# Attention layer: work units re-split between prologue, hand-scheduled loop and tail; operand splits of the branch output moved earlier, with more of the output projection inside the manual block

A Trainium2 kernel in Tile, reviewed for correctness before it was run.

## The reference

~~~python
import jax, jax.numpy as jnp
from jax import lax
import numpy as np
D_MODEL = 2048
BATCH = 1
SEQ = 256
DEPTH = 2
GRID_W = 64
CTX_LEN = 256
N_MIXERS = 3
EXPAND = 2
D_BRANCH = EXPAND * D_MODEL
FNET_GROUPS = 16
FNET_GROUP_DIM = D_BRANCH // FNET_GROUPS
ATTN_HEAD_DIM = 64
ATTN_Q_HEADS = D_BRANCH // ATTN_HEAD_DIM
ATTN_KV_HEADS = 8
ATTN_GROUP = ATTN_Q_HEADS // ATTN_KV_HEADS
WINDOW = 128
ATTN_BLOCK = 128
ROPE_BASE = 10000.0
GMLP_CHUNK = 128
GMLP_GROUPS = 16
GMLP_GROUP_DIM = D_BRANCH // GMLP_GROUPS
EPS = 1e-6
NEG_INF = -1e30
kernel_name = 'hybrid_fnet_swa_gmlp_prefix_dit'
def _rmsnorm(x, g):
    x32 = x.astype(jnp.float32)
    y = x32 * lax.rsqrt(jnp.mean(x32 * x32, axis=-1, keepdims=True) + EPS)
    return (y * g.astype(jnp.float32)).astype(x.dtype)
def _layernorm(x, g, b):
    x32 = x.astype(jnp.float32)
    mu = jnp.mean(x32, axis=-1, keepdims=True)
    var = jnp.mean(jnp.square(x32 - mu), axis=-1, keepdims=True)
    y = (x32 - mu) * lax.rsqrt(var + EPS)
    return (y * g.astype(jnp.float32) + b.astype(jnp.float32)).astype(x.dtype)
def _rope_half(xp, pos):
    nf = xp.shape[-1] // 2
    inv = ROPE_BASE ** (-jnp.arange(nf, dtype=jnp.float32) / nf)
    ang = pos[:, None] * inv[None, :]
    cos = jnp.cos(ang)[None, :, None, :]
    sin = jnp.sin(ang)[None, :, None, :]
    x1, x2 = xp[..., :nf], xp[..., nf:]
    return jnp.concatenate([x1 * cos - x2 * sin, x1 * sin + x2 * cos], axis=-1)
def _axial_rope(x, rows, cols):
    half = x.shape[-1] // 2
    x32 = x.astype(jnp.float32)
    out = jnp.concatenate([_rope_half(x32[..., :half], rows), _rope_half(x32[..., half:], cols)], axis=-1)
    return out.astype(x.dtype)
def _fourier_branch(h, w_in, w_mix):
    b, n, _ = h.shape
    u, z = jnp.split(h @ w_in, 2, axis=-1)
    ug = u.reshape(b, n, FNET_GROUPS, FNET_GROUP_DIM).astype(jnp.float32)
    f = jnp.fft.fft2(ug, axes=(1, 3), norm='ortho').real.astype(h.dtype)
    f = jnp.einsum('bngc,gcd->bngd', f, w_mix).reshape(b, n, D_BRANCH)
    return f * jax.nn.silu(z)
def _gmlp_branch(h, w_in, w_s, b_s, ln_g, ln_b):
    b, n, _ = h.shape
    uv, z = jnp.split(h @ w_in, [2 * D_BRANCH], axis=-1)
    u, v = jnp.split(jax.nn.gelu(uv), 2, axis=-1)
    v = _layernorm(v, ln_g, ln_b)
    vc = v.reshape(b, n // GMLP_CHUNK, GMLP_CHUNK, GMLP_GROUPS, GMLP_GROUP_DIM)
    s = jnp.einsum('gst,bktgc->bksgc', w_s, vc) + b_s.T[:, :, None]
    return u * s.reshape(b, n, D_BRANCH) * jax.nn.silu(z)
def _attend_with_sink(q, k, v, sink, mask=None):
    s = jnp.einsum('bqhgd,bkhd->bhgqk', q, k).astype(jnp.float32) * (ATTN_HEAD_DIM ** -0.5)
    if mask is not None:
        s = jnp.where(mask, s, NEG_INF)
    sk = jnp.broadcast_to(sink.astype(jnp.float32)[None, :, :, None, None], s.shape[:-1] + (1,))
    p = jax.nn.softmax(jnp.concatenate([s, sk], axis=-1), axis=-1)[..., :-1]
    return jnp.einsum('bhgqk,bkhd->bqhgd', p.astype(v.dtype), v)
def _attention_branch(h, hc, w_in, sink, rows, cols, need_ctx):
    b, n, _ = h.shape
    lc = hc.shape[1]
    kvw = ATTN_KV_HEADS * ATTN_HEAD_DIM
    q, k, v, z = jnp.split(h @ w_in, [D_BRANCH, D_BRANCH + kvw, D_BRANCH + 2 * kvw], axis=-1)
    kc, vc = jnp.split(hc @ w_in[:, D_BRANCH:D_BRANCH + 2 * kvw], 2, axis=-1)
    kc = kc.reshape(b, lc, ATTN_KV_HEADS, ATTN_HEAD_DIM)
    vc = vc.reshape(b, lc, ATTN_KV_HEADS, ATTN_HEAD_DIM)
    sink = sink.reshape(ATTN_KV_HEADS, ATTN_GROUP)
    q = _axial_rope(q.reshape(b, n, ATTN_Q_HEADS, ATTN_HEAD_DIM), rows, cols)
    k = _axial_rope(k.reshape(b, n, ATTN_KV_HEADS, ATTN_HEAD_DIM), rows, cols)
    v = v.reshape(b, n, ATTN_KV_HEADS, ATTN_HEAD_DIM)
    nb = n // ATTN_BLOCK
    qb = q.reshape(b, nb, ATTN_BLOCK, ATTN_KV_HEADS, ATTN_GROUP, ATTN_HEAD_DIM)
    def band(t):
        tp = jnp.pad(t, ((0, 0), (ATTN_BLOCK, ATTN_BLOCK), (0, 0), (0, 0)))
        tp = tp.reshape(b, nb + 2, ATTN_BLOCK, ATTN_KV_HEADS, ATTN_HEAD_DIM)
        return jnp.concatenate([tp[:, :-2], tp[:, 1:-1], tp[:, 2:]], axis=2)
    kw, vw = band(k), band(v)
    q_off = jnp.arange(ATTN_BLOCK)
    k_off = jnp.arange(3 * ATTN_BLOCK) - ATTN_BLOCK
    ctx_mask = jnp.ones((ATTN_BLOCK, lc), dtype=bool)
    def block(args):
        qi, ki, vi, blk = args
        qpos = blk * ATTN_BLOCK + q_off
        kpos = blk * ATTN_BLOCK + k_off
        valid = (jnp.abs(qpos[:, None] - kpos[None, :]) <= WINDOW) & ((kpos >= 0) & (kpos < n))[None, :]
        mask = jnp.concatenate([valid, ctx_mask], axis=1)
        keys = jnp.concatenate([ki, kc], axis=1)
        vals = jnp.concatenate([vi, vc], axis=1)
        return _attend_with_sink(qi, keys, vals, sink, mask)
    o = lax.map(block, (jnp.moveaxis(qb, 1, 0), jnp.moveaxis(kw, 1, 0), jnp.moveaxis(vw, 1, 0), jnp.arange(nb)))
    y = jnp.moveaxis(o, 0, 1).reshape(b, n, D_BRANCH) * jax.nn.silu(z)
    if not need_ctx:
        return y, None
    qc = (hc @ w_in[:, :D_BRANCH]).reshape(b, lc, ATTN_KV_HEADS, ATTN_GROUP, ATTN_HEAD_DIM)
    zc = hc @ w_in[:, D_BRANCH + 2 * kvw:]
    oc = _attend_with_sink(qc, kc, vc, sink).reshape(b, lc, D_BRANCH)
    return y, oc * jax.nn.silu(zc)
def setup_inputs(seed: int = 0) -> dict:
    key = jax.random.key(seed)
    ks = jax.random.split(key, 18)
    n_of = [len(range(m, DEPTH, N_MIXERS)) for m in range(N_MIXERS)]
    kvw2 = 2 * ATTN_KV_HEADS * ATTN_HEAD_DIM
    def nrm(k, shape, s):
        return jax.random.normal(k, shape, jnp.float32) * s
    return {
        'x': nrm(ks[0], (BATCH, SEQ, D_MODEL), 1.0),
        'c': nrm(ks[1], (BATCH, D_MODEL), 1.0),
        'ctx': nrm(ks[2], (BATCH, CTX_LEN, D_MODEL), 1.0),
        'c_ctx': nrm(ks[3], (D_MODEL,), 1.0),
        'norm_g': 1.0 + nrm(ks[4], (DEPTH, D_MODEL), 0.02),
        'ada_w': nrm(ks[5], (DEPTH, D_MODEL, 3 * D_MODEL), 0.5 * D_MODEL ** -0.5),
        'ada_b': nrm(ks[6], (DEPTH, 3 * D_MODEL), 0.02),
        'w_out': nrm(ks[7], (DEPTH, D_BRANCH, D_MODEL), D_BRANCH ** -0.5),
        'fnet_w_in': nrm(ks[8], (n_of[0], D_MODEL, 2 * D_BRANCH), D_MODEL ** -0.5),
        'fnet_w_mix': nrm(ks[9], (n_of[0], FNET_GROUPS, FNET_GROUP_DIM, FNET_GROUP_DIM), FNET_GROUP_DIM ** -0.5),
        'attn_w_in': nrm(ks[10], (n_of[1], D_MODEL, 2 * D_BRANCH + kvw2), D_MODEL ** -0.5),
        'attn_sink': nrm(ks[11], (n_of[1], ATTN_Q_HEADS), 0.5),
        'gmlp_w_in': nrm(ks[12], (n_of[2], D_MODEL, 3 * D_BRANCH), D_MODEL ** -0.5),
        'gmlp_w_s': nrm(ks[13], (n_of[2], GMLP_GROUPS, GMLP_CHUNK, GMLP_CHUNK), GMLP_CHUNK ** -0.5),
        'gmlp_b_s': 1.0 + nrm(ks[14], (n_of[2], GMLP_GROUPS, GMLP_CHUNK), 0.02),
        'gmlp_ln_g': 1.0 + nrm(ks[15], (n_of[2], D_BRANCH), 0.02),
        'gmlp_ln_b': nrm(ks[16], (n_of[2], D_BRANCH), 0.02),
        'final_g': 1.0 + nrm(ks[17], (D_MODEL,), 0.02),
    }
def reference(x, c, ctx, c_ctx, norm_g, ada_w, ada_b, w_out, fnet_w_in, fnet_w_mix, attn_w_in, attn_sink,
              gmlp_w_in, gmlp_w_s, gmlp_b_s, gmlp_ln_g, gmlp_ln_b, final_g):
    n = x.shape[1]
    ROWS = n // GRID_W
    rows = jnp.repeat(jnp.arange(ROWS, dtype=jnp.float32), GRID_W)
    cols = jnp.tile(jnp.arange(GRID_W, dtype=jnp.float32), ROWS)
    xc = ctx
    for i in range(DEPTH):
        kind, j = i % N_MIXERS, i // N_MIXERS
        need_ctx = i < DEPTH - 1
        shift, scale, gate = jnp.split((jax.nn.silu(c) @ ada_w[i] + ada_b[i])[:, None, :], 3, axis=-1)
        h = _rmsnorm(x, norm_g[i]) * (1 + scale) + shift
        hc = None
        if need_ctx or kind == 1:
            shift_c, scale_c, gate_c = jnp.split(jax.nn.silu(c_ctx) @ ada_w[i] + ada_b[i], 3)
            hc = _rmsnorm(xc, norm_g[i]) * (1 + scale_c) + shift_c
        if kind == 0:
            y = _fourier_branch(h, fnet_w_in[j], fnet_w_mix[j])
            yc = _fourier_branch(hc, fnet_w_in[j], fnet_w_mix[j]) if need_ctx else None
        elif kind == 1:
            y, yc = _attention_branch(h, hc, attn_w_in[j], attn_sink[j], rows, cols, need_ctx)
        else:
            y = _gmlp_branch(h, gmlp_w_in[j], gmlp_w_s[j], gmlp_b_s[j], gmlp_ln_g[j], gmlp_ln_b[j])
            yc = (_gmlp_branch(hc, gmlp_w_in[j], gmlp_w_s[j], gmlp_b_s[j], gmlp_ln_g[j], gmlp_ln_b[j])
                  if need_ctx else None)
        x = x + gate * (y @ w_out[i])
        if need_ctx:
            xc = xc + gate_c * (yc @ w_out[i])
    return _rmsnorm(x, final_g)
_drawn_inputs = setup_inputs
def setup_inputs(seed=0):
    import zlib
    import numpy as np
    out = dict(_drawn_inputs(seed))
    spreads = {}
    factors = {'ctx': 4.084, 'norm_g': 8.0, 'ada_b': 4.499, 'attn_sink': 8.0, 'final_g': 2.823}
    for name, (base, spread) in spreads.items():
        noise = np.random.default_rng([zlib.crc32(name.encode()), seed]).standard_normal(out[name].shape)
        drawn = base * np.exp(spread * noise) if base else spread * noise
        out[name] = __import__('jax').numpy.asarray(drawn.astype(out[name].dtype))
    for name, factor in factors.items():
        out[name] = (out[name] * factor).astype(out[name].dtype)
    return out
~~~

## The kernel before

This version passed the check below.

Parts that the change does not touch are left out, as marked.

~~~python
from contextlib import ExitStack, nullcontext
import numpy as np
import concourse.bass as bass
import concourse.tile as tile
from concourse import mybir
from concourse._compat import with_exitstack
from concourse.masks import make_identity
F32 = mybir.dt.float32
F32R = mybir.dt.float32r
AF = mybir.ActivationFunctionType
ALU = mybir.AluOpType
AX = mybir.AxisListType
P = 128
D = 2048
KT = D // P
DB = 4096
NB = DB // P
N = 256
G = 16
GD = 256
NE = 6
EPS = 1e-6
@with_exitstack
def tile_dit(ctx: ExitStack, tc: tile.TileContext, a: dict, out: bass.AP):
    nc = tc.nc
    V, S, PE, GP = nc.vector, nc.scalar, nc.tensor, nc.gpsimd
    const = ctx.enter_context(tc.tile_pool(name="const", bufs=1))
    rawp = ctx.enter_context(tc.tile_pool(name="raw", bufs=3))
    wsp = ctx.enter_context(tc.tile_pool(name="ws", bufs=6))
    actp = ctx.enter_context(tc.tile_pool(name="act", bufs=20))
    pp = ctx.enter_context(tc.tile_pool(name="ps", bufs=8, space=bass.MemoryType.PSUM))
    dram = ctx.enter_context(tc.tile_pool(name="dram", bufs=1, space=bass.MemoryType.DRAM))
    def psum():
        return pp.tile([P, 512], F32, tag="ps", name="ps")
    def raw(src, q=None):
        t = rawp.tile([P, D], F32, tag="raw", name="raw")
        n = src.shape[-1]
        last_dma[0] = (q or nc.sync).dma_start(t[:, :n], src).ins
        return t
    last_dma = [None]
    def act(dt=F32):
        return actp.tile([P, 512], dt, tag="act", name="act")
    def cload(name, shape, q=None, pool=const):
        t = pool.tile(shape, F32, tag=name, name=name)
        (q or nc.gpsimd).dma_start(t, a[name])
        return t
    def split(h, l, src):
        S.copy(h, src)
        V.tensor_tensor(l, src, h.bitcast(F32), op=ALU.subtract)
    def ws(name, dt=F32):
        return wsp.tile([P, 1024], dt, tag="ws", name=name)
# ... lines 52 to 63 left out
    epsd = const.tile([P, 1], F32, name="epsd")
# ... lines 65 to 74 left out
    ident = const.tile([P, P], F32, name="ident")
    make_identity(nc, ident)
    ones = const.tile([P, 1], F32, name="ones")
    GP.memset(ones, 1.0)
    mhalf = const.tile([P, 4], F32, name="mhalf")
# ... lines 80 to 85 left out
    gs0 = const.tile([P, KT, 2], F32, name="gs0")
    sh0 = const.tile([P, KT, 2], F32, name="sh0")
    gt0 = const.tile([P, KT, 2], F32, name="gt0")
    gs1 = const.tile([P, KT, 2], F32, name="gs1")
    sh1 = const.tile([P, KT, 2], F32, name="sh1")
    gt1 = const.tile([P, KT, 1], F32, name="gt1")
# ... lines 92 to 95 left out
    root_set = const.tile([P, 1], F32, name="root_set")
    S.activation(root_set, epsd, AF.Sqrt)
    sel = const.tile([P, 2], F32, name="sel")
    V.tensor_reduce(sel, ident.rearrange("p (c s) -> p s c", s=32)[:, 0:2, :], axis=AX.X, op=ALU.add)
    def load_uh(g, kh, ld=raw):
        v = ld(a["wu"][g, kh])[:, : 8 * 2 * 127].rearrange("p (k s c) -> p k s c", k=8, s=2)
        m = wsp.tile([P, 8, 127], F32, tag="ws", name="wm")
# ... lines 103 to 105 left out
    def wf(name, dt=F32):
        return wfp.tile([P, 1024], dt, tag="wf", name=name)
# ... lines 108 to 114 left out
    def raw_u(src):
# ... lines 116 to 118 left out
        t = rawu.tile([P, D], F32, tag="rawu", name="rawu")
# ... lines 120 to 125 left out
    adap = lay0.enter_context(tc.tile_pool(name="ada", bufs=1))
    hxp = lay0.enter_context(tc.tile_pool(name="hx", bufs=14))
    c32 = adap.tile([P, KT, 32], F32, name="c32")
# ... lines 129 to 131 left out
    def hxt(dt=F32):
        return hxp.tile([P, 512], dt, tag="hx", name="hx")
    def h_tile(k):
        return hxt(F32R) if k in outer else act(F32R)
    r_bc = adap.tile([P, 512], F32, name="r_bc")
# ... lines 137 to 140 left out
    sx = sta.enter_context(tc.tile_pool(name="sx", reuse_waits="tile", bufs=1))
    zd = [dram.tile([P, 512], F32, name=f"zd{b}") for b in range(NE)]
    wu0 = []
    with tc.tile_pool(name="st", reuse_waits="tile", bufs=1, side="right") as st, ExitStack() as sts:
        dm = sx.tile([P, 2, N], F32, name="dm")
        ss = st.tile([P, 4, 4], F32, name="ss")
        rr = st.tile([P, 4], F32, name="rr")
        f0 = st.tile([P, KT, 2], F32, name="f0")
        sh16 = st.tile([P, KT, 2], F32, name="sh16")
# ... lines 150 to 152 left out
        def raw_st(src):
            n = ring[0] % ring[1]
            ring[0] += 1
            if n < 3:
                t = rawp.tile([P, D], F32, tag="raw", name="raw")
            elif n < 5:
                t = st.tile([P, D], F32, tag="raw2", name="raw2", bufs=2)
            else:
                t = r3[0].tile([P, D], F32, tag="raw3", name="raw3")
# ... lines 162 to 167 left out
        def ext(dt=F32):
            return extp[0].tile([P, 512], dt, tag="ext", name="ext")
# ... lines 170 to 177 left out
        for t in range(4):
            xn.append(sx.tile([P, D], F32, tag="xn", name="xn", bufs=4))
# ... lines 180 to 188 left out
        def square(t, n=2, b=0):
            w = 2048 // n
            for c, f in enumerate((S, V)):
                dump = wsp.tile([P, 1024], F32, tag="ws", name="dump")[:, 0:w]
# ... lines 193 to 198 left out
        def norm(s, between=lambda: None, under=lambda: None):
            q = slice(2 * s, 2 * s + 2)
            s2 = st.tile([P, 2], F32, name=f"s2{s}")
            with tc.issue_after(rend[0]) if s else nullcontext():
                V.tensor_reduce(s2, ss[:, q, 0 : 2 if s else 4], axis=AX.X, op=ALU.add)
            v, r, t = (st.tile([P, 2], F32, name=f"r{n}{s}") for n in "vrt")
            chain = root(r, v, t, s2, None, between)[1]
            dh = sx.tile([P, 2, N], F32R, name=f"dh{s}")
            dl = sx.tile([P, 2, N], F32R, name=f"dl{s}")
# ... lines 208 to 217 left out
        def xsplit(t, c):
            h, l = (sx.tile([P, 512], F32R, tag=f"xs{j}", name=f"xs{j}", bufs=4) for j in range(2))
# ... lines 220 to 264 left out
        def rows_of(which):
            r = st.tile([P, 512], F32, tag="rows", name="rows")
            S.copy(r, oa.pop(which))
            return r
        def turn():
# ... lines 270 to 276 left out
            mod = st.tile([P, 4, 2], F32, tag="mod", name="mod")
# ... lines 278 to 284 left out
        def z_load(i):
            if i:
                t = [wf("wr"), wf("wr"), (ws if i == 2 else wf)("wr")]
            else:
                t = [sx.tile([P, D], F32, tag="xn", name="xn", bufs=4) for _ in range(2)]
# ... lines 290 to 328 left out
        def hx_prep(k):
# ... lines 330 to 336 left out
            h, l = (x.rearrange("p (s j) -> p s j", s=2) for x in (h, l))
            with tc.issue_after(z_l[min(k + 1, k // 4 * 4 + 3)]):
                for s in range(2):
                    V.scalar_tensor_tensor(f0[:, k, s : s + 1], rawx[i][s][:, kk * N : kk * N + 1], gs0[:, k, s : s + 1], sh16[:, k, s : s + 1], op0=ALU.mult, op1=ALU.add)
                V.tensor_copy(h[:, :, 0], f0[:, k, :])
                V.tensor_tensor(l[:, :, 0], f0[:, k, :], h[:, :, 0].bitcast(F32), op=ALU.subtract)
            hx.append((h, l))
        early, late = range(NE // 2), range(NE // 2, NE)
        square(0, 4, 0)
        square(0, 4, 2)
# ... lines 347 to 408 left out
        wfp = us.enter_context(tc.tile_pool(name="wfp", reuse_waits="tile", bufs=8))
        extp.append(sts.enter_context(tc.tile_pool(name="extp", reuse_waits="tile", bufs=10, side="right")))
        r3.append(sts.enter_context(tc.tile_pool(name="raw3", reuse_waits="tile", bufs=1, side="right")))
        ub = us.enter_context(tc.tile_pool(name="ub", reuse_waits="tile", bufs=1))
        ch = ub.tile([P, 4, P], F32R, name="ch")
        cl = ub.tile([P, 4, P], F32R, name="cl")
        ring[:] = 0, 6
        for i in range(4):
            for j in range(4):
                k = 4 * i + j
                if j == 0:
                    for m in range(4):
                        if k + m:
                            z_x(k + m)
                if i == 3 and j == 2:
                    with tc.issue_after(z_l[k + 1]):
                        wur = [load_uh(0, kh, raw_st) for kh in range(2)]
                hx_prep(k)
                z_step(k, early)
                if rows and j % 2:
                    turn()
                z_step(k, late)
                if k < 11:
                    ada(10 + 2 * k, 11 + 2 * k)
                if j == 1 and i < 3:
                    wr = z_load(i + 1)
                    for m in range(2):
                        x_load(2 * i + 2 + m)
                if i == 2 and j == 2:
                    cst = wsp.tile([P, 4, P], F32, tag="ws", name="cst")
# ... lines 439 to 450 left out
    uc = us.enter_context(tc.tile_pool(name="uc", reuse_waits="tile", bufs=2, side="right"))
    mk = cload("mk", [96, G], pool=adap)
    wsr = wsp.tile([P, 512], F32, tag="ws", name="wsr")
# ... lines 454 to 459 left out
    ua = us.enter_context(tc.tile_pool(name="ua", reuse_waits="tile", bufs=2))
    def load_m(g):
        m = uc.tile([P, 2, GD], F32, tag="m", name="m", bufs=1) if g else wsp.tile([P, 2, GD], F32, tag="ws", name="m")
        (nc.scalar if g else nc.gpsimd).dma_start(m, a["wm"][g])
        mt = wsp.tile([P, 2, GD], F32, tag="ws", name="mt")
        lr = uc.tile([P, 2, GD], F32R, tag="ml", name="ml")
        mh = uc.tile([P, 2, GD], F32R, tag="mh", name="mh")
# ... lines 467 to 477 left out
        pqh = ua.tile([P, 512], F32R, tag="pqh", name="pqh")
        pql = ua.tile([P, 512], F32R, tag="pql", name="pql")
        split(pqh, pql, o)
        sp = ua.tile([96, GD], F32R, tag="sp", name="sp")
# ... lines 482 to 485 left out
    fd = [dram.tile([P, 512], F32, name=f"fd{b}") for b in range(NB)]
    rawu = us.enter_context(tc.tile_pool(name="rawu", reuse_waits="tile", bufs=1))
    up = us.enter_context(tc.tile_pool(name="up", reuse_waits="tile", bufs=2))
    asp = up.tile([96, 2, 130], F32R, name="asp", bufs=1)
    for g in range(G):
        w = load_u(g) if g else wu0
        if g == 0:
            am = []
            for i in range(2):
                mh = up.tile([P, 2, P], F32R, name=f"mh{i}", bufs=1)
                ml = up.tile([P, 2, P], F32R, name=f"ml{i}", bufs=1)
# ... lines 497 to 517 left out
        if g == 0:
            o2 = psum()[0:64, 0:260].rearrange("p (s j) -> p s j", s=2)
            for k in range(KT):
                for x_ in hx[k]:
                    sp_end = PE.matmul(o2, sphl[k // 8][:, k % 8], x_[:, :, 0:130], start=k == 0 and x_ is hx[k][0], stop=k == KT - 1 and x_ is hx[k][1]).ins
            osl = up.tile([32, 2, 130], F32, name="osl", bufs=1)
            S.copy(osl, o2[32:64])
            osp = up.tile([32, 2, 130], F32, name="osp", bufs=1)
# ... lines 526 to 537 left out
        ph = up.tile([127, 2, 130], F32R, tag="aph", name="aph")
        pl = up.tile([127, 2, 130], F32R, tag="apl", name="apl")
        split(ph, pl, oa["p"])
        def mix(g=g, mh=mh, ml=ml, ph=ph, pl=pl, pqh=pqh, pql=pql, sp=sp):
            for db in range(2):
# ... lines 543 to 551 left out
                gsb = up.tile([P, 2, P], F32, tag="gsb", name="gsb")
                S.copy(gsb, gv)
                ft = up.tile([P, 2, N], F32, tag="ft", name="ft")
# ... lines 555 to 568 left out
    def ada_jobs():
        for pieces in ((0,), (1, 2, 3)):
            for kh in range(2):
                cb = adat.tile([P, 2, 1024], F32, tag="cb", name="cb")
# ... lines 573 to 576 left out
                for i in pieces:
                    for fg in range(8):
                        w = raw(a["adw"][i, kh, fg])
                        for f in range(2):
                            wf = w[:, f * 1024 : (f + 1) * 1024]
                            for s in range(2 if i < 3 else 1):
                                V.tensor_tensor_reduce(junk if s == 0 and i < 3 else wf, wf, cb[:, s], 1.0, 0.0, ALU.mult, ALU.add, acc[:, i, kh, fg * 2 + f, s : s + 1])
                        if kh == 1 and fg == 7:
                            ada_done(i)
                        yield
        while True:
            yield
    ada = ada_jobs()
    adat = lay0.enter_context(tc.tile_pool(name="adat", bufs=1))
    junk = adat.tile([P, 1024], F32, name="junk")
    acc = adat.tile([P, 4, 2, KT, 2], F32, name="acc")
    with tc.tile_pool(name="yp", reuse_waits="tile", bufs=32) as ypool:
        ys = []
        for b in range(NB):
            y = ypool.tile([P, 512], F32, tag="y", name="y")
# ... lines 597 to 610 left out
        with tc.tile_pool(name="zp", reuse_waits="tile", bufs=2) as zp:
            def z_out(b, o):
                y = ys[b]
                z = zp.tile([P, 512], F32, tag="z", name="z")
# ... lines 615 to 621 left out
            for kg in range(4):
                wr = rawp.tile([P, D], F32, tag="raw", name="raw")
# ... lines 624 to 641 left out
            for b in range(NE):
                z = zp.tile([P, 512], F32, tag="z", name="z")
                with tc.issue_after(last_dma[0]):
                    nc.sync.dma_start(z, zd[b])
                V.tensor_tensor(ys[b], ys[b], z, op=ALU.mult)
            for b in range(NE + 4, NB):
                w = ws_split(raw(a["wz"][b - 4]))
                with tc.issue_after(last_dma[0]):
# ... lines 650 to 663 left out
        def evac0(k, o):
# ... lines 665 to 672 left out
            if k in (13, 14):
                late.append(t2)
            elif 0 < k < 15:
                V.tensor_tensor(sqs[0], sqs[0], t2, op=ALU.add)
            else:
# ... lines 678 to 686 left out
        for i in range(32):
# ... lines 688 to 700 left out
            if i == 31:
                kv_raw = raw(a["wkv"][0])
                kv_h = wsp.tile([P, 1024], F32R, tag="ws", name="wh")
                kv_l = wsp.tile([P, 1024], F32R, tag="ws", name="wl")
# ... lines 705 to 708 left out
            for j, b in [(j, b) for b in range(8) for j in range(2)] if edge else [(j, b) for j in range(2) for b in range(8)]:
                q = slice(b * P, (b + 1) * P)
                mm3(o[b], w[j][0][:, q], w[j][1][:, q], *yy[i, j], kg + j == 0, kg * 2 + j == NB - 1)
                if kg == 15 and j == 1:
                    evac0(sw * 8 + b, o[b])
    x1d = dram.tile([2, P, D], F32, name="x1d")
    gated = dram.tile([1, D], F32, name="gated")
    vd = dram.tile([8, 32, 16, 64], F32, name="vd")
# ... lines 717 to 728 left out
    gr = const.tile([KT, P], F32, name="gr")
# ... lines 730 to 740 left out
    for i in (1, 0):
        for t in range(4):
            with tc.issue_after(p_end[0]):
                p_end[0] = PE.matmul(o[:, t * 64 : (t + 1) * 64], sqs[i][:, t * P : (t + 1) * P], ones[:, 0:1].broadcast_to([P, 64]), start=i == 1 and t == 0, stop=i == 0 and t == 3).ins
    qr, qv, qt = (const.tile([P, 4], F32, name=f"q{n}") for n in "rvt")
    with tc.issue_after(add_end[0]):
# ... lines 747 to 768 left out
    l1c = ctx.enter_context(tc.tile_pool(name="l1c", reuse_waits="tile", bufs=1))
# ... lines 770 to 772 left out
    nsink = l1c.tile([P, 64], F32, name="nsink")
    V.tensor_scalar(nsink, sink, -1.0, None, op0=ALU.mult)
    def roped(dst, src, tb, pool, tag="rt", eng=V):
        t2 = pool.tile([P, 512], F32, tag=tag, name="rt")
# ... lines 777 to 784 left out
    with tc.tile_pool(name="h1", reuse_waits="tile", bufs=16) as h1p:
        hx1 = []
        kT = []
        with tc.tile_pool(name="kvp", reuse_waits="tile", bufs=2) as kvp:
            hc1 = []
            for k in range(KT):
                hx = h1p.tile([P, 512], F32R, tag="h1", name="h1")
                hc = kvp.tile([P, 512], F32R, tag="h1c", name="h1c", bufs=16)
                t = kvp.tile([P, 512], F32, tag="ht", name="ht")
# ... lines 794 to 798 left out
                if k == 0:
                    hx_first = (hx_end, hx_act)
                    with tc.issue_after(hx_act):
                        while turned:
                            x1_out(*turned.pop(0))
                hx1.append(hx)
# ... lines 805 to 821 left out
            for tb in range(4):
                t = kvp.tile([P, 512], F32, tag="v", name="v", bufs=4)
# ... lines 824 to 826 left out
                t = kvp.tile([P, 512], F32, tag="kr", name="kr", bufs=4)
                if tb < 2:
                    roped(t, o[tb][0], tb, kvp)
                else:
                    S.copy(t, o[tb][0])
                kr.append(t)
            for hp in range(4):
                o = psum()
                for tb in range(4):
                    PE.transpose(o[:, tb * P : (tb + 1) * P], kr[tb][:, hp * P : (hp + 1) * P], ident)
                t = act()
                S.copy(t, o)
                kT.append(t)
        y1 = []
        raw1, fin = [None], []
        oA, curw, kg1, yh = [], [None], [0], []
        with tc.tile_pool(name="ye", reuse_waits="tile", bufs=6) as yep, ExitStack() as ats:
            at = ats.enter_context(tc.tile_pool(name="at", reuse_waits="tile", bufs=2))
            kk_hold = []
            kk, qq, obs, szs = {}, {}, {}, {}
            defer = []
            def w1_next():
                n = kg1[0]
                kg1[0] += 1
                if n % 2 == 0:
                    raw1[0] = raw(a["wo1a"][n // 2])
                return half_split(raw1[0], n % 2)
            def y_split(k):
                if k < 6:
                    t = yep.tile([P, 512], F32R, tag='ye', name='ye')
                elif k < 10:
                    t = act(F32R)
                else:
                    t = (h1p if k < 26 else fin[0]).tile([P, 512], F32R, tag="h1" if k < 26 else "ys", name="ys", bufs=16 if k < 26 else 6)
                split(t[:, 0:N], t[:, N : 2 * N], y1[k // 2][:, (k % 2) * N : (k % 2 + 1) * N])
                yh.append(t)
            def o1_step(k, os_, wh, wl):
                while len(yh) <= min(k + 3, NB - 1) and (len(yh) < 26 or fin):
                    y_split(len(yh))
                for tb in range(2):
                    mm3(os_[tb], yh[k][:, tb * P : (tb + 1) * P], yh[k][:, N + tb * P : N + (tb + 1) * P], wh, wl, k == 0, k == NB - 1)
            now, posts, rests, turns = [-1], [], [], {}
            def prep_kk(hk):
                kkh = at.tile([P, 512], F32R, tag="kkh", name="kkh")
                kkl = at.tile([P, 512], F32R, tag="kkl", name="kkl")
                b = (hk % 2) * 64
                src = kT[hk // 2][b : b + 64, :]
                with tc.issue_after(kk_hold[0]) if hk < 2 else nullcontext():
                    for c in (0, 64):
                        S.copy(kkh[c : c + 64, :], src)
                for c in (0, 64):
                    (GP if hk else V).tensor_tensor(kkl[c : c + 64, :], src, kkh[b : b + 64, :].bitcast(F32), op=ALU.subtract)
                kk[hk] = (kkh, kkl)
            def finish_q(hk, oq):
                qr = []
                for tb in range(2):
                    t = act()
                    if hk == 0:
                        roped(t, oq[tb], tb, actp, "act")
                    else:
                        t0 = act()
                        S.copy(t0, oq[tb])
                        roped(t, t0, tb, actp, "act", GP)
                    qr.append(t)
                if now[0] < 0:
                    prep_kk(hk)
                    for p2 in range(2):
                        defer.append(lambda p2=p2: q_cast(hk, p2, q_turn(p2, qr)))
                else:
                    posts.append((now[0] + 1, lambda: prep_kk(hk)))
                    for p2 in range(2):
                        turns[now[0] + 2 + p2] = lambda p2=p2: (hk, p2, q_turn(p2, qr))
            def q_turn(p2, qr):
                o = psum()
                for pr in range(2):
                    for tb in range(2):
                        c = (p2 * 2 + pr) * P
                        PE.transpose(o[:, (pr * 2 + tb) * P : (pr * 2 + tb + 1) * P], qr[tb][:, c : c + P], ident)
                return o
            def q_cast(hk, p2, o):
                qa = at.tile([P, 512], F32R, tag="qa", name="qa")
                qb = at.tile([P, 512], F32R, tag="qb", name="qb")
                S.copy(qa[0:64, :], o[0:64, :])
                S.copy(qb[64:128, :], o[64:128, :])
                def low():
                    V.tensor_tensor(qa[64:128, :], o[0:64, :], qa[0:64, :].bitcast(F32), op=ALU.subtract)
                    V.tensor_tensor(qb[0:64, :], o[64:128, :], qb[64:128, :].bitcast(F32), op=ALU.subtract)
                qq[hk, p2] = (qa, qb)
                second(low)
            def units():
                order = [("q", 0)]
                for hk in range(8):
                    if hk < 7:
                        order.append(("q", hk + 1))
                    order += [("z", b) for b in range(hk * 4, hk * 4 + 4)]
                for kind, n in order:
                    if kind == "q":
                        oq = []
                        for kg in range(4):
                            for i in range(2):
                                yield kind, n, kg * 2 + i, oq
                    else:
                        oz = []
                        for i in range(2):
                            yield kind, n, i, oz
                for k in range(0, 26, 2):
                    yield "o", k // 2, 0, None
            ulist = list(units())
            raws1 = {}
            pos = [0]
            def prep(u):
                kind, n, i, _ = u
                if kind == "o":
                    if i == 1:
                        return None
                    return w1_next()
                src = (kind, n, i // 2)
                if src not in raws1:
                    raws1[src] = raw(a["wq"][n, i // 2] if kind == "q" else a["wz1"][n])
                return half_split(raws1[src], i % 2)
            ready = {}
            def w_cast(n):
                if n >= len(ulist) or n in ready:
                    return
                kind, b, i, _ = ulist[n]
                if kind == "o":
                    if b % 2 == 0:
                        raw1[0] = raw(a["wo1a"][b // 2])
                    t, i = raw1[0], b % 2
                    kg1[0] = b + 1
                else:
                    src = (kind, b, i // 2)
                    if src not in raws1:
                        raws1[src] = raw(a["wq"][b, i // 2] if kind == "q" else a["wz1"][b])
                    t, i = raws1[src], i % 2
                h = ws("wh", F32R)
                cast[0] = S.copy(h, t[:, i * 1024 : (i + 1) * 1024]).ins
                ready[n] = [h, None, t[:, i * 1024 : (i + 1) * 1024]]
            def w_low(n):
                if n < len(ulist) and ready[n][1] is None:
                    ready[n][1] = ws("wl", F32R)
                    V.tensor_tensor(ready[n][1], ready[n][2], ready[n][0].bitcast(F32), op=ALU.subtract)
            def w_prep(n):
                w_cast(n)
                w_low(n)
            def second(f):
                if now[0] < 0:
                    f()
                else:
                    rests.append((now[0], f))
            def post(f):
                if now[0] < 0:
                    f()
                else:
                    posts.append((now[0] + 1, f))
            def emit_unit():
                if pos[0] >= len(ulist):
                    return
                kind, n, i, o = ulist[pos[0]]
                w = ready.pop(pos[0])[:2]
                if pos[0] == 3:
                    kk_hold.append(cast[0])
                pos[0] += 1
                if kind == "o":
                    if n == 0 and i == 0:
                        oA.extend([psum(), psum()])
                    for i in range(2):
# ... lines 994 to 1018 left out
            def finish_z(n, o):
                if n % 4 == 0:
                    szs[n // 4] = at.tile([P, 4, N], F32, tag="th", name="th", bufs=1)
                th = szs[n // 4][:, n % 4, :]
                zs = at.tile([P, N], F32, tag="zs", name="zs", bufs=3)
                S.copy(zs, o[:, N : 2 * N])
                def total():
                    V.tensor_tensor(zs, o[:, 0:N], zs, op=ALU.add)
                    S.activation(th, zs, AF.Tanh, scale=0.5)
                    rests.append((now[0] + 1, lambda: V.scalar_tensor_tensor(th, th, 1.0, zs, op0=ALU.add, op1=ALU.mult)))
                second(total)
            pts, hds = {}, {}
# ... lines 1031 to 1043 left out
            def s_max(i):
                so = hds[i]
                mx = at.tile([P, 2], F32, tag="mx", name="mx")
                for tb in range(2):
                    V.tensor_tensor_reduce(so[tb], so[tb], mask[:, tb, :], -0.125, nsink[:, i : i + 1], ALU.add, ALU.min, mx[:, tb : tb + 1])
                hds[i] = mx, so
            def s_exp(i):
                mx, so = hds[i]
                pt = at.tile([P, 2, 512], F32, tag="p", name="p")
                sm = at.tile([P, 2], F32, tag="sm", name="sm")
                es = at.tile([P, 2], F32, tag="es", name="es")
# ... lines 1055 to 1060 left out
                V.tensor_tensor(sm, sm, es, op=ALU.add)
                V.reciprocal(sm, sm)
                for tb in range(2):
                    S.activation(pt[:, tb, :], pt[:, tb, :], AF.Copy, scale=sm[:, tb : tb + 1])
                pts[i] = pt
            pall = at.tile([P, 2, 16, 4, 2, 32], F32, tag="pall", name="pall", bufs=1)
            vrep = [None]
            def load_v(hk):
                vrep[0] = at.tile([P, 16, 64], F32, tag="vr", name="vr", bufs=1)
                for b in range(4):
                    nc.gpsimd.dma_start(vrep[0][b * 32 : b * 32 + 32], vd[hk])
            def x_turn(i):
                V.transpose(pall[:, i % 2, :, i // 2 % 4].rearrange("p b t i -> p t b i"), pts.pop(i).rearrange("p t (b j) -> p t b j", j=32))
            def stage_o():
                oo = [psum() for _ in range(4)]
                for b in range(16):
                    for hh in range(2):
                        for g in range(4):
                            q = slice(g * 32, g * 32 + 32)
                            PE.matmul(oo[g][hh * 64 : hh * 64 + 64, 0:N], vrep[0][q, b, :], pall[q, hh, b].rearrange("p k t i -> p (k t i)"), start=b == 0, stop=b == 15)
                return oo
            def emit_y(hk, oo):
                th = szs.pop(hk)
                for p2 in range(2):
                    y1.append(act())
                    for g in range(4):
                        dst, z = (x.rearrange("p k (t g i) -> p k t g i", t=2, g=4)[:, :, :, g, :] for x in (y1[-1].rearrange("p (k n) -> p k n", k=2), th[:, p2 * 2 : p2 * 2 + 2]))
                        src = oo[g][:, p2 * P : (p2 + 1) * P].rearrange("p (k t i) -> p k t i", k=2, t=2)
                        V.scalar_tensor_tensor(dst, src, 0.5, z, op0=ALU.mult, op1=ALU.mult)
            for i in range(11):
                w_prep(pos[0])
                w_prep(pos[0] + 1)
                emit_unit()
                if i >= 8 and defer:
                    defer.pop(0)()
            load_v(0)
            w_prep(pos[0])
            w_prep(pos[0] + 1)
            engines = {mybir.EngineType.PE, mybir.EngineType.DVE, mybir.EngineType.Activation}
            def run(jobs):
                for p in [p for p in jobs if p[0] <= now[0]]:
                    jobs.remove(p)
                    p[1]()
            share = (1, 2, 3, 2, 2, 2, 2, 2)
            with tc.manual_schedule(engines=engines):
                s_mm(0)
                w_cast(pos[0] + 2)
                for i in range(64):
                    now[0], m = i, share[i % 8] + (i > 61)
                    oo = None
                    s_max(i)
                    if i:
                        x_turn(i - 1)
                    emit_unit()
                    s_exp(i)
                    run(posts)
                    w_cast(pos[0] + 2)
                    s_norm(i)
                    w_low(pos[0] + 1)
                    if i + 1 < 64:
                        s_mm(i + 1)
                    run(rests)
                    if i % 8 == 0 and i:
                        oo = stage_o()
                        emit_y(i // 8 - 1, oo)
                        load_v(i // 8)
                    for _ in range(m - 1):
                        w_low(pos[0] + 2)
                        emit_unit()
                        w_cast(pos[0] + 2)
                    if i in turns:
                        args = turns.pop(i)()
                        posts.append((i + 1, lambda args=args: q_cast(*args)))
                x_turn(63)
                now[0] = 64
                run(rests)
                run(posts)
                emit_y(7, stage_o())
            ats.close()
            with tc.tile_pool(name="fin", reuse_waits="tile", bufs=1) as fp:
                fin.append(fp)
                gbc = fp.tile([P, D], F32, name="gbc")
                nc.gpsimd.dma_start(gbc, gated.broadcast_to([P, D]))
                x2 = []
                for tb in range(2):
                    x2.append([act() for _ in range(4)])
                    for c in range(4):
                        nc.gpsimd.dma_start(x2[tb][c], x1d[tb, :, c * 512 : (c + 1) * 512])
                fg = fp.tile([P, D], F32, name="fg")
                nc.gpsimd.dma_start(fg, a["fg"].broadcast_to([P, D]))
                ss = fp.tile([P, 10], F32, name="ss")
                def evac(tb, cb, o):
                    q, t, x = slice(cb * 512, (cb + 1) * 512), act(), x2[tb][cb]
                    V.tensor_tensor(t, o, gbc[:, q], op=ALU.mult)
                    V.tensor_tensor(x, x, t, op=ALU.add)
                    S.activation(t, x, AF.Square, accum_out=ss[:, tb * 4 + cb : tb * 4 + cb + 1])
                    if cb < 3:
                        GP.tensor_tensor(x, x, fg[:, q], op=ALU.mult)
                def part(tb, j, o):
                    q, t, x = slice(1536 + j * 256, 1792 + j * 256), act()[:, 0:256], x2[tb][3][:, j * 256 : (j + 1) * 256]
                    V.tensor_tensor(t, o, gbc[:, q], op=ALU.mult)
                    V.tensor_tensor(x, x, t, op=ALU.add)
                    S.activation(t, x, AF.Square, accum_out=ss[:, 8 + j : 9 + j])
                def known(tb, w, src, b):
                    t = fp.tile([P, 1], F32, tag=f"kn{w}{tb}", name="kn")
                    if w > 1:
                        V.tensor_reduce(t, src, axis=AX.X, op=ALU.add)
                        src = t
                    u = fp.tile([P, 1], F32, tag=f"ku{w}{tb}", name="ku")
                    V.tensor_scalar(u, src, 1.0 / D, b, op0=ALU.mult, op1=ALU.add)
                    return u
                for k in range(26, NB, 2):
                    w = w1_next()
                    for i in range(2):
                        o1_step(k + i, oA, *(t[:, i * 512 : (i + 1) * 512] for t in w))
                for tb in range(2):
                    evac(tb, 0, oA[tb])
                o = [[psum() for _ in range(2)] for _ in range(2)]
                for kg in range(16):
                    w = ws_split(raw(a["wo1b"][kg]))
                    for j in range(2):
                        k = kg * 2 + j
                        wh, wl = w[j]
                        for tb in range(2):
                            for c in range(2):
                                q = slice(c * 512, (c + 1) * 512)
                                mm3(o[tb][c], yh[k][:, tb * P : (tb + 1) * P], yh[k][:, N + tb * P : N + (tb + 1) * P], wh[:, q], wl[:, q], k == 0, k == NB - 1)
                for tb in range(2):
                    for c in range(2):
                        evac(tb, 1 + c, o[tb][c])
                o = [psum() for _ in range(2)]
                def step(k, tb, wh, wl, q=slice(0, 512)):
                    mm3(o[tb][:, q], yh[k][:, tb * P : (tb + 1) * P], yh[k][:, N + tb * P : N + (tb + 1) * P], wh[:, q], wl[:, q], k == 0, k == (NB - 1, NB - 5)[tb])
                def finish(tb, col, base):
                    r, v, t = (fp.tile([P, 1], F32, name=f"f{n}{tb}") for n in "rvt")
                    root(r, v, t, ss[:, col : col + 1], base)
                    for c in (2, 0, 3, 1):
                        t = x2[tb][c]
                        if c == 3:
                            V.scalar_tensor_tensor(t, t, r, fg[:, c * 512 : (c + 1) * 512], op0=ALU.mult, op1=ALU.mult)
                        elif c == 2:
                            V.tensor_scalar(t, t, r, None, op0=ALU.mult)
                        else:
                            S.activation(t, t, AF.Copy, scale=r)
                        (nc.scalar if tb and c == 1 else nc.sync).dma_start(out[tb * P : (tb + 1) * P, c * 512 : (c + 1) * 512], t)
                held = []
                for kg in range(8):
# ... lines 1208 to 1236 left out
                for j in range(2):
                    oh = psum()[:, 0:256]
                    for i, (k, (wh, wl)) in enumerate(held[-4:]):
                        q = slice(j * 256, (j + 1) * 256)
                        mm3(oh, yh[k][:, P : 2 * P], yh[k][:, N + P : 2 * N], wh[:, q], wl[:, q], i == 0, i == 3)
                    part(1, j, oh)
                    if j == 0:
# ... lines 1244 to 1248 left out
def _tables():
# ... lines 1250 to 1266 left out
    inv = np.float32(10000.0) ** (-np.arange(16, dtype=np.float32) / np.float32(16))
    pos = np.stack([np.floor(tok / 64), tok % 64], 1)
    an = (pos[:, :, None] * inv[None, None, :]).astype(f64)
    cs = np.stack([np.cos(an), np.cos(an)], 2).reshape(N, 64)
    sn = np.stack([-np.sin(an), np.sin(an)], 2).reshape(N, 64)
# ... lines 1272 to 1279 left out
def _layout(i):
# ... lines 1281 to 1305 left out
    m["wz0"] = ac(wf[:, DB : DB + 512].reshape(4, 4, P, 512).transpose(0, 2, 1, 3).reshape(4, P, D))
    m["wz"] = ac(wf[:, DB + 512 :].reshape(KT, P, NB - 4, P).transpose(2, 1, 0, 3).reshape(NB - 4, P, D))
    wo = i["w_out"][0]
    m["wo0"] = ac(wo.reshape(16, 2, P, 2, 1024).transpose(3, 0, 2, 1, 4).reshape(2, 16, P, D))
# ... lines 1310 to 1314 left out
    m["wq"] = ac(wa[:, :DB].reshape(4, 4, P, 8, 512).transpose(3, 0, 2, 1, 4).reshape(8, 4, P, D))
    m["wz1"] = ac(wa[:, DB + 1024 :].reshape(KT, P, NB, P).transpose(2, 1, 0, 3).reshape(NB, P, D))
    w1 = i["w_out"][1]
    for nm, c0, kn, cn in (("wo1a", 0, 4, 512), ("wo1b", 512, 2, 1024), ("wo1c", 1536, 4, 512)):
        m[nm] = ac(w1[:, c0 : c0 + cn].reshape(NB // kn, kn, P, cn).transpose(0, 2, 1, 3).reshape(NB // kn, P, D))
    m["sink"] = ac(np.broadcast_to(i["attn_sink"][0], (P, 64)))
    m["fg"] = ac(i["final_g"].reshape(1, D))
    return m
_OUT = (N, D)
def kernel(**inputs):
# ... lines 1325 to 1329 left out
    aps = {k: nc.dram_tensor(f"in_{k}", v.shape, F32, kind="ExternalInput").ap() for k, v in arrays.items()}
    out = nc.dram_tensor("out_0", _OUT, F32, kind="ExternalOutput").ap()
# ... lines 1332 to 1336 left out
~~~

## The change

The change aims to keep the tensor engine fed around the hand-ordered head loop. One query-projection unit moves from the freely scheduled prologue to the head of the manual block, so it runs just ahead of the first score matmuls. Ten high/low splits of finished branch outputs are spread over chosen loop trips instead of bunching at the output projection. A fourteenth projection unit (k = 26, 27) is placed between the last attention-value matmuls and their evacuation, leaving only k = 28 to 31 for the final section.

~~~diff
--- before.py
+++ after.py
@@ -853,16 +853,16 @@
                 return half_split(raw1[0], n % 2)
             def y_split(k):
                 if k < 6:
                     t = yep.tile([P, 512], F32R, tag='ye', name='ye')
-                elif k < 10:
+                elif k < 10 or 26 <= k < 28:
                     t = act(F32R)
                 else:
                     t = (h1p if k < 26 else fin[0]).tile([P, 512], F32R, tag="h1" if k < 26 else "ys", name="ys", bufs=16 if k < 26 else 6)
                 split(t[:, 0:N], t[:, N : 2 * N], y1[k // 2][:, (k % 2) * N : (k % 2 + 1) * N])
                 yh.append(t)
             def o1_step(k, os_, wh, wl):
-                while len(yh) <= min(k + 3, NB - 1) and (len(yh) < 26 or fin):
+                while len(yh) <= min(k + 3, NB - 1) and (len(yh) < 28 or fin):
                     y_split(len(yh))
                 for tb in range(2):
                     mm3(os_[tb], yh[k][:, tb * P : (tb + 1) * P], yh[k][:, N + tb * P : N + (tb + 1) * P], wh, wl, k == 0, k == NB - 1)
             now, posts, rests, turns = [-1], [], [], {}
@@ -928,9 +928,9 @@
                     else:
                         oz = []
                         for i in range(2):
                             yield kind, n, i, oz
-                for k in range(0, 26, 2):
+                for k in range(0, 28, 2):
                     yield "o", k // 2, 0, None
             ulist = list(units())
             raws1 = {}
             pos = [0]
@@ -1086,9 +1086,9 @@
                     for g in range(4):
                         dst, z = (x.rearrange("p k (t g i) -> p k t g i", t=2, g=4)[:, :, :, g, :] for x in (y1[-1].rearrange("p (k n) -> p k n", k=2), th[:, p2 * 2 : p2 * 2 + 2]))
                         src = oo[g][:, p2 * P : (p2 + 1) * P].rearrange("p (k t i) -> p k t i", k=2, t=2)
                         V.scalar_tensor_tensor(dst, src, 0.5, z, op0=ALU.mult, op1=ALU.mult)
-            for i in range(11):
+            for i in range(10):
                 w_prep(pos[0])
                 w_prep(pos[0] + 1)
                 emit_unit()
                 if i >= 8 and defer:
@@ -1100,10 +1100,14 @@
             def run(jobs):
                 for p in [p for p in jobs if p[0] <= now[0]]:
                     jobs.remove(p)
                     p[1]()
+            early = (11, 12, 13, 14, 19, 20, 54, 55, 56, 57)
             share = (1, 2, 3, 2, 2, 2, 2, 2)
             with tc.manual_schedule(engines=engines):
+                w_cast(pos[0] + 2)
+                emit_unit()
+                w_low(pos[0] + 1)
                 s_mm(0)
                 w_cast(pos[0] + 2)
                 for i in range(64):
                     now[0], m = i, share[i % 8] + (i > 61)
@@ -1119,8 +1123,10 @@
                     w_low(pos[0] + 1)
                     if i + 1 < 64:
                         s_mm(i + 1)
                     run(rests)
+                    if i in early:
+                        y_split(len(yh))
                     if i % 8 == 0 and i:
                         oo = stage_o()
                         emit_y(i // 8 - 1, oo)
                         load_v(i // 8)
@@ -1131,12 +1137,11 @@
                     if i in turns:
                         args = turns.pop(i)()
                         posts.append((i + 1, lambda args=args: q_cast(*args)))
                 x_turn(63)
-                now[0] = 64
-                run(rests)
-                run(posts)
-                emit_y(7, stage_o())
+                oo = stage_o()
+                emit_unit()
+                emit_y(7, oo)
             ats.close()
             with tc.tile_pool(name="fin", reuse_waits="tile", bufs=1) as fp:
                 fin.append(fp)
                 gbc = fp.tile([P, D], F32, name="gbc")
@@ -1168,9 +1173,9 @@
                         src = t
                     u = fp.tile([P, 1], F32, tag=f"ku{w}{tb}", name="ku")
                     V.tensor_scalar(u, src, 1.0 / D, b, op0=ALU.mult, op1=ALU.add)
                     return u
-                for k in range(26, NB, 2):
+                for k in range(28, NB, 2):
                     w = w1_next()
                     for i in range(2):
                         o1_step(k + i, oA, *(t[:, i * 512 : (i + 1) * 512] for t in w))
                 for tb in range(2):
~~~

## The check

The check is the build for the chip, then a run in the instruction-level simulator with its race detector on. The run must end, and the outputs must be finite and agree with the reference within bounds. The ways it can end:

A. it passes
B. a data race: two accesses to the same memory (SBUF, PSUM or DRAM) that nothing orders, a PSUM bank conflict among them
C. a semaphore race: a wait that different increments can meet, or an increment or clear that is not ordered with a wait and can change what the wait sees
D. deadlock or hang: instructions wait on each other for ever, whether the build finds the cycle, the simulator stops, or the run times out
E. NaN or inf turns up in an output or on the way
F. wrong values: finite, but they differ from the reference by more than the check allows
G. a read of memory that was never written or still holds another tile's data, or an access out of bounds
H. the build refuses the kernel: no space, an operand or instruction that the hardware rules do not allow, or a check of the builder such as low-precision accumulation
I. the chip stops the program with an error

## The review, before the run

**Unit count.** `ulist` holds 64 q units, 64 z units and now 14 o units, 142 in all. Emission is 10 in the prologue, 1 at the head of the manual block, 130 in the loop (8 × 16, plus 2 for `i > 61`) and 1 in the tail, also 142.

**Weight readiness at entry.** After ten prologue trips `pos` is 10, and the two `w_prep` calls make 10 and 11 complete. The manual head casts 12, emits 10, then `w_low(pos[0] + 1)` finishes 12. `w_cast(pos[0] + 2)` then casts 13. The loop starts with `pos` 11, 11 and 12 complete and 13 cast, exactly as before, so every later trip number is unchanged.

**Weight readiness at exit.** Trip 63 starts at `pos` 138. It casts 141, completes 140, then completes 141 before emitting 139 and 140. The tail `emit_unit()` therefore pops a full pair. At most six `ws` tiles are live (139, 140, 141), which equals `bufs=6` and is the loop's steady state.

**Deferred q casts.** `finish_q(0)` runs at unit 7 and queues two jobs. Trips 8 and 9 pop both, so shortening the range to 10 loses none.

**Removed `run(rests)` and `run(posts)`.** This needs a proof that both lists are empty.
- The last z unit, 127, is the second unit of trip 58. Its `total` runs by trip 59 and the final `scalar_tensor_tensor` on `th` at trip 60.
- The last q unit, 111, falls in trip 50. Its turns and casts end around trips 53 to 55, even if the hidden caller defers `finish_q` by one trip.
- The o units queue nothing in the visible code. `szs[7]` is complete before `emit_y(7, oo)`.

**Early splits.** k = 0 to 3 at trips 11 to 14 need `y1[0]` and `y1[1]`, written at trip 8. k = 4, 5 at trips 19 and 20 need `y1[2]`, written at trip 16. k = 6 to 9 at trips 54 to 57 need `y1[3]` and `y1[4]`, written at trips 16 and 24. The first six fill the six `ye` slots, which nothing else uses. That pool's memory came from `kvp`, whose accessors all precede the block in code.

**`act` slots, 20 of them.** A shortage inside the fixed engine order would be a deadlock if what frees the slot stands behind the waiter.
- Around trip 50 the old code held 12 `y1`, one `kT` and up to 6 rope tiles. The new code has already released three `y1`.
- At trip 54 nine `y1` remain, perhaps with two `qr`, plus the new split.
- After trip 57 there are nine `y1` and four splits.
- At o11, k = 23 pulls in split 26, and at o12, k = 24 pulls in split 27, both from `y1[13]`, written at trip 56. By then nearly all other `y1` are released.
- At the start of the final section six splits, two `y1` and eight `x2` make 16, and the evacuation temporaries recycle.

**`h1` slots.** Split 10 is first asked for by o3 at trip 60. The last reader of `hx1` is unit 127 at trip 58.

**Split limit.** o13 asks for up to 30, but `len(yh) < 28 or fin` stops at 28 while `fin` is empty. The final section splits 28 to 31 into `ys`, using four of six slots.

**Weights for k = 26 to 31.** Unit b = 13 uses the second half of the `raw1[0]` loaded for b = 12 and sets `kg1` to 14. `w1_next` then loads `wo1a[7]` for n = 14 and reuses it for n = 15. Every k appears once.

**PSUM.** In the tail, `oA` takes two banks and `stage_o` four, of eight. The Trainium skill's PSUM page limits a start matmul's clearing to its own bank and quadrants, so `stage_o` does not disturb the open `oA` sums.

**Names.** The new `early` rebinds an outer name last used in layer 0. `oo` and `now` have no later readers.

The place that deserves the least trust is the dropped drain of `rests` and `posts`, since part of `emit_unit` is hidden. The trip counts close it.

A 0.87, B 0.01, C 0.01, D 0.05, E 0.01, F 0.02, G 0.01, H 0.02, I 0.00

Forecast: A

## The result

The version deadlocked.

~~~text
DeadlockException: Deadlock detected!
Tile raw_15301 (needed by I-15302, InstDMACopy from kernel.py::38) is waiting for a slot of tag 'raw' (without tag= or offset=, a tile's tag is its name) of pool 'raw' (bufs=3); all of that tag's slots are held by raw_14951, raw_15187, raw_15255.
Tile th_14948 (needed by I-14969, InstActivation from kernel.py::1027) is waiting for a slot of tag 'th' (without tag= or offset=, a tile's tag is its name) of pool 'at' (bufs=1); all of that tag's slots are held by th_14642.
Tile ps_15157 (needed by I-15158, InstMatmult from kernel.py::1040) is waiting for a slot of tag 'ps' (without tag= or offset=, a tile's tag is its name) of pool 'ps' (bufs=8); all of that tag's slots are held by ps_14903, ps_14961, ps_14964, ps_14973, ps_14974, ps_14975, ps_14976, ps_15124.
If the tiles on a line above must be live at the same time, raise bufs= for their tag or give some of them another tag.
  line 1337, in kernel: with tile.TileContext(nc, schedule_with_timeline_sim=True) as tc:
~~~

## The repair

A later version passed the same check. Against the failing version:

~~~diff
--- before.py
+++ after.py
@@ -855,19 +855,19 @@
                 if k < 6:
                     t = yep.tile([P, 512], F32R, tag='ye', name='ye')
                 elif k < 10 or 26 <= k < 28:
                     t = act(F32R)
                 else:
                     t = (h1p if k < 26 else fin[0]).tile([P, 512], F32R, tag="h1" if k < 26 else "ys", name="ys", bufs=16 if k < 26 else 6)
                 split(t[:, 0:N], t[:, N : 2 * N], y1[k // 2][:, (k % 2) * N : (k % 2 + 1) * N])
                 yh.append(t)
             def o1_step(k, os_, wh, wl):
-                while len(yh) <= min(k + 3, NB - 1) and (len(yh) < 28 or fin):
+                while len(yh) <= min(k + 2, NB - 1) and (len(yh) < 28 or fin):
                     y_split(len(yh))
                 for tb in range(2):
                     mm3(os_[tb], yh[k][:, tb * P : (tb + 1) * P], yh[k][:, N + tb * P : N + (tb + 1) * P], wh, wl, k == 0, k == NB - 1)
             now, posts, rests, turns = [-1], [], [], {}
             def prep_kk(hk):
                 kkh = at.tile([P, 512], F32R, tag="kkh", name="kkh")
                 kkl = at.tile([P, 512], F32R, tag="kkl", name="kkl")
                 b = (hk % 2) * 64
                 src = kT[hk // 2][b : b + 64, :]
@@ -912,30 +912,34 @@
                     V.tensor_tensor(qa[64:128, :], o[0:64, :], qa[0:64, :].bitcast(F32), op=ALU.subtract)
                     V.tensor_tensor(qb[0:64, :], o[64:128, :], qb[64:128, :].bitcast(F32), op=ALU.subtract)
                 qq[hk, p2] = (qa, qb)
                 second(low)
             def units():
                 order = [("q", 0)]
                 for hk in range(8):
                     if hk < 7:
                         order.append(("q", hk + 1))
+                    else:
+                        order += [("o", n) for n in range(4)]
                     order += [("z", b) for b in range(hk * 4, hk * 4 + 4)]
                 for kind, n in order:
                     if kind == "q":
                         oq = []
                         for kg in range(4):
                             for i in range(2):
                                 yield kind, n, kg * 2 + i, oq
+                    elif kind == "o":
+                        yield kind, n, 0, None
                     else:
                         oz = []
                         for i in range(2):
                             yield kind, n, i, oz
-                for k in range(0, 28, 2):
+                for k in range(8, 28, 2):
                     yield "o", k // 2, 0, None
             ulist = list(units())
             raws1 = {}
             pos = [0]
             def prep(u):
                 kind, n, i, _ = u
                 if kind == "o":
                     if i == 1:
                         return None
@@ -1095,19 +1099,19 @@
                     defer.pop(0)()
             load_v(0)
             w_prep(pos[0])
             w_prep(pos[0] + 1)
             engines = {mybir.EngineType.PE, mybir.EngineType.DVE, mybir.EngineType.Activation}
             def run(jobs):
                 for p in [p for p in jobs if p[0] <= now[0]]:
                     jobs.remove(p)
                     p[1]()
-            early = (11, 12, 13, 14, 19, 20, 54, 55, 56, 57)
+            early = (11, 12, 13, 14, 19, 20, 52, 53, 54, 55)
             share = (1, 2, 3, 2, 2, 2, 2, 2)
             with tc.manual_schedule(engines=engines):
                 w_cast(pos[0] + 2)
                 emit_unit()
                 w_low(pos[0] + 1)
                 s_mm(0)
                 w_cast(pos[0] + 2)
                 for i in range(64):
                     now[0], m = i, share[i % 8] + (i > 61)
~~~

## Which parts matter

Each of these was run through the same check:

- only the part of the repair at lines 864 to 864 (from `while len(yh) <= min(k + 3, NB - 1) and (len(yh) < 28 or fin):`) of the failing version: deadlocked, as before
- only the part of the repair at lines 921 to 921 (from `order += [("z", b) for b in range(hk * 4, hk * 4 + 4)]`) of the failing version: deadlocked ("DeadlockException: Deadlock detected! / Tile ys_15166 (needed by I-15167, InstTensorCopy from kernel.py::48) is waiting for a slot of tag 'h1' of pool 'h1' (bufs=16); all of that tag's slots are held by h1_9306, h1_9327, h1_9336, h1_9345, h1_9354, h1_9363, h1_9372, h1_9381, h1_9390, h1_9399, h1_9408, h1_9417, h1_9426, h1_9435, h1_9444, h1_9453. / Tile raw_15326 (needed by I-15327, InstDMACopy from kernel.py::38) is waiting for a slot of tag 'raw' (without tag= or offset=, a tile's tag is its name) of pool 'raw' (bufs=3); all of that tag's slots are held ")
- only the part of the repair at lines 928 to 928 (from `else:`) of the failing version: deadlocked, as before
- only the part of the repair at lines 932 to 932 (from `for k in range(0, 28, 2):`) of the failing version: was refused by the build ("IndexError: list index out of range /   line 1338, in kernel: tile_dit(tc, aps, out) /   line 1135, in tile_dit: emit_unit()")
- only the part of the repair at lines 1104 to 1104 (from `early = (11, 12, 13, 14, 19, 20, 54, 55, 56, 57)`) of the failing version: passed the check

## Why

**The fault** is the trip-56 entry of `early = (11, 12, 13, 14, 19, 20, 54, 55, 56, 57)`. It puts an ACT-then-DVE pair between a Tanh that waits for a slot and the last reads that must finish before that slot is free.

**Which `th` tiles.** Tag `th` has `bufs=1`, so the tile of one head group needs the previous group's tile released. The last reader of group 6's tile is `emit_y(6, oo)`, at trip 56. Most z groups start after that point, because eight q units precede them. Group 7 has none (`if hk < 7:`), so z units 28 to 31 follow 24 to 27 directly, as units 120 to 127.

Trip 48 starts at unit 107. With shares 1, 2, 3, 2, 2, 2, 2, 2, trip 55 emits units 121 and 122. Unit 121 completes z 28. The call of `finish_z` lies in lines left out. The old version passed with the same trip numbers, and that rules out trip 55. `post` is the visible helper that defers by one trip, which puts the Tanh in `run(rests)` of trip 56, and the message's numbers below fit that. At trip 55 it would already have blocked ACT ahead of trip 56's exponentials, and with them the DVE work before `emit_y(6)`.

**Code order in trip 56:**
1. `run(rests)` traces `S.activation(th, zs, AF.Tanh, scale=0.5)` on ACT.
2. `if i in early:` traces `y_split(8)`: `S.copy(h, src)` on ACT, then the subtract on DVE.
3. `stage_o()` runs on PE.
4. `emit_y(6, oo)` runs on DVE.

The order of ACT, DVE and PE is fixed by `tc.manual_schedule(engines=engines)`. The Tanh, earlier in code, waits for `emit_y(6)`, later in code. `emit_y(6)` stands behind the subtract on DVE. The subtract needs the copy, and the copy stands behind the Tanh on ACT. That closes the cycle.

Without the split, nothing on DVE between Tanh and `emit_y(6)` needs a later ACT result, so the old version passed.

**The message fits.** The Tanh is I-14969, for `th_14948`, held out by `th_14642`. The four consecutive tiles `ps_14973` to `ps_14976` match `stage_o`'s four banks, written and never evacuated. The three numbers between fit one `act` tile, one copy and one subtract, if tiles and instructions share a counter. The `ps` and `raw` waiters come later and follow from the stall: banks are not evacuated, and weight tiles are not cast by the blocked ACT.

**The repair.** The `early` line alone passes. Trips 52 to 55 put all four splits before the Tanh is traced, so the cycle is gone rather than hidden. Splits 6 to 9 read `y1[3]` and `y1[4]`, written at trips 16 and 24, so they can move earlier. Dropping or moving only the 56 entry should do as well (not run).

The other parts are not needed. `k + 2` alone and the `elif` alone deadlocked as before. The shorter `range(8, 28, 2)` alone was refused with an IndexError under `emit_unit()`: without an o unit 0, `oA`, which is filled at `n == 0`, stays empty, and that fits the error. Adding the four o entries to `order` alone, which without the `elif` yields each of them twice, deadlocked with a waiter on tag `h1`.

Together those parts move o 0 to 3 ahead of z 28. By count, that also carries its Tanh past `emit_y(6)`. Whether they would pass with the old `early` was not run. `k + 2` keeps o3 (k = 7) from asking for split 10, which uses `h1` slots that the last z units still read.

## On a chip

The deadlock was found at the build, so nothing reached a chip. If this order were emitted with its slot wait, it would hang there too: the PSUM page of the Trainium skill says the ScalarE and VectorE queues are strict FIFO, so the copy cannot pass the Tanh and `emit_y` cannot pass the subtract. Nothing was run on a chip.

## The review in hindsight

The review chose A with D at 0.05. The step that failed is the paragraph "Early splits". It checked that the source `y1` tiles were already written and that the `ye` slots and their memory were free, not where each split falls in the fixed engine order.

It stated a principle, "A shortage inside the fixed engine order would be a deadlock", which holds where what frees the slot stands behind the waiter, directly or through another engine, but applied it to `act`, with `ws` and `h1` counted beside it. `th`, with `bufs=1`, was never counted. It appears in "the final `scalar_tensor_tensor` on `th` at trip 60" and in "`szs[7]` is complete before `emit_y(7, oo)`", which ask when group 7 is finished, not when its first write may begin.

The assumption left unchecked was that a split with ready inputs is harmless at any trip. `split` is a copy on S followed by a subtract on V, so it couples the two fixed orders. Trip 56 is the only entry of `early` divisible by 8. Printed code shows that in such a trip the split falls between `run(rests)` and `stage_o()`/`emit_y`.

The review counted unit 127 to trip 58. The same count puts unit 121 at trip 55, one trip from `emit_y(6)`. The call of `finish_z` is left out, so the exact trip had to be inferred from the old version passing. The place named as least trusted, the dropped drain of `rests` and `posts`, was not the fault.

## What to carry to other kernels

When work is inserted into a hand-fixed engine order, check more than its inputs and its own slots. Find each instruction that waits for a slot, find the later instruction that frees it, and see whether the inserted work lies between them. A two-engine helper there can close a cycle even though every tile it touches is ready. Give tags with `bufs=1` and the last group of an irregular order the closest count: here group 7 lacked the q units that spaced the other groups apart.
